# A change to a kernel

A Trainium2 kernel in Tile. Each change is traced through the code before it is run; then its result is given, and at the end why.

## The inputs

From the reference program:

~~~python
D_MODEL = 1024
BATCH = 1
SEQ = 1024
DEPTH = 1
GLA_HEADS = 4
GLA_KEY_DIM = D_MODEL // 2
GLA_VALUE_DIM = D_MODEL
GLA_HEAD_K = GLA_KEY_DIM // GLA_HEADS
GLA_HEAD_V = GLA_VALUE_DIM // GLA_HEADS
GATE_RANK = 16
GATE_NORMALIZER = 16.0
CHUNK = 64
POOL_GROUPS = 4
POOL_WIDTH = D_MODEL // 2
POOL_GROUP_W = POOL_WIDTH // POOL_GROUPS
POOL_OUT_GROUP_W = D_MODEL // POOL_GROUPS
POOL_WINDOWS = (2, 4, 8, 16)
N_BRANCHES = 2
D_FF = -(-8 * D_MODEL // (3 * 256)) * 256
IN_WIDTH = 2 * GLA_KEY_DIM + 2 * GLA_VALUE_DIM + 2 * GATE_RANK + POOL_WIDTH + N_BRANCHES * D_MODEL
EPS = 1e-6
ML_HEADS = 4
ML_QK = 64
ML_V = 128
ML_CONV = 4
ML_CHUNK = 64
MLA_HEADS = 8
MLA_NOPE = 64
MLA_ROPE = 32
MLA_V = 64
MLA_Q_RANK = 256
MLA_KV_RANK = 128
ROPE_THETA = 10000.0
Q_BLOCK = 128
D_FF_2 = 4 * D_MODEL
ML_WIDTH = ML_HEADS * ML_V
MLA_WIDTH = MLA_HEADS * MLA_V
MIX_WIDTH = ML_WIDTH + MLA_WIDTH
QK_COLS = 2 * ML_HEADS * ML_QK
GATE_COLS = 2 * ML_HEADS
_drawn_inputs = setup_inputs
def setup_inputs(seed=0):
    out = dict(first_inputs(seed))
    for name, value in second_inputs(seed + 1).items():
        if name != "x":
            out[name + "_2"] = value
    return out
def setup_inputs(seed=0):
    import zlib
    import numpy as np
    out = dict(_drawn_inputs(seed))
    spreads = {}
    factors = {'b_decay_fwd': 3.6,
     'b_decay_bwd': 3.493,
     'conv_b_2': 23.009,
     'q_norm_2': 6.955,
     'kv_norm_2': 4.3,
     'ml_head_norm_2': 8.0}
    for name, (base, spread) in spreads.items():
        noise = np.random.default_rng([zlib.crc32(name.encode()), seed]).standard_normal(out[name].shape)
        drawn = base * np.exp(spread * noise) if base else spread * noise
        out[name] = jnp.asarray(drawn.astype(out[name].dtype))
    for name, factor in factors.items():
        out[name] = (out[name] * factor).astype(out[name].dtype)
    return out
~~~

## The kernel

This version passes the check below. Parts that the changes do not touch are left out, as marked.

~~~python
from contextlib import ExitStack
import numpy as np
import concourse.bass as bass
import concourse.tile as tile
from concourse import mybir
from concourse._compat import with_exitstack
from concourse.masks import make_identity
F32 = mybir.dt.float32
F32R = mybir.dt.float32r
BF16 = mybir.dt.bfloat16
I32 = mybir.dt.int32
AF = mybir.ActivationFunctionType
ALU = mybir.AluOpType
AX = mybir.AxisListType
PSUM = bass.MemoryType.PSUM
DRAM = bass.MemoryType.DRAM
P = 128
S = 1024
D = 1024
NT = S // P
KD = D // P
HALF = 512
EPS = 1e-6
# ... lines 24 to 30 stand in the diff
FF = 2816
FF2 = 4096
@with_exitstack
def tile_blocks(ctx, tc, A, out):
    nc = tc.nc
    act, dve, pool, pe, dma = nc.scalar, nc.vector, nc.gpsimd, nc.tensor, nc.sync
    def open_pool(es, name, bufs=1, **kw):
        return es.enter_context(tc.tile_pool(name=name, bufs=bufs, reuse_waits="tile", **kw))
    uid = [0]
    def nm(base):
        uid[0] += 1
        return f"{base}{uid[0]}"
    def f(ap):
        return ap.bitcast(F32)
    const = ctx.enter_context(tc.tile_pool(name="const", bufs=1))
    up = ctx.enter_context(tc.tile_pool(name="up", bufs=1))
# ... lines 47 to 50 left out
    def open_w(nraw=0):
        es = ExitStack()
        W.update(b=open_pool(es, nm("wb")), nraw=nraw, es=es, turn=[])
    def w_either(shape, dtype, n):
        if not W["turn"]:
            W["turn"] = [0, 1, 1, 0]
        return (W["b"] if W["turn"].pop(0) else wa).tile(shape, dtype, tag="w", name=nm(n), bufs=3)
# ... lines 58 to 67 left out
    ident = const.tile([P, P], F32, name="ident")
    make_identity(nc, ident)
    mhalf = const.tile([P, 8], F32, name="mhalf")
    pool.memset(mhalf, -0.5)
    def split(hl_hi, hl_lo, src):
        act.copy(out=hl_hi, in_=src)
        dve.tensor_sub(out=hl_lo, in0=src, in1=hl_hi)
# ... lines 75 to 85 left out
    def wview(w, k0, kn, c0, cn):
        return w[k0 * P:(k0 + kn) * P, c0:c0 + cn].rearrange("(k p) n -> p k n", p=P)
# ... lines 88 to 100 left out
    def panel(src, c0):
        return load_w([wview(src, 0, KD, c0, P)], KD)
    def fm_psum(w, X, half):
        ps = psum_big("psf")
        mm3(ps, [((w[:, 0, k], w[:, 1, k]), act_k(X, k, half)) for k in range(KD)])
        return ps
    def tok_weights(src, segs, a=4, place=None):
        return [load_w([wview(src, a * kg, a, c0, cn) for c0, cn in segs], a, place) for kg in range(KD // a)]
    def tok_psum(ps, X, t, ws):
        a = KD // len(ws)
        mm3(ps, [(act_tok(X, k, t), (ws[k // a][:, 0, k % a, :], ws[k // a][:, 1, k % a, :])) for k in range(KD)])
    def rstd_of(ss, n, width, out, tmp):
        dve.tensor_scalar(out=tmp, in0=ss, scalar1=1.0 / n, scalar2=EPS, op0=ALU.mult, op1=ALU.add)
        pool.tensor_tensor(out=out, in0=tmp, in1=mhalf[:, 0:width], op=ALU.pow)
    def norm_rows(tp, x, g, dst, junk):
        st = tp.tile([P, 4], F32, tag="st", name=nm("st"), bufs=4)
        act.activation(out=junk, in_=x, func=AF.Square, accum_out=st[:, 0:1])
        rstd_of(st[:, 0:1], D, 1, st[:, 2:3], st[:, 1:2])
        dve.scalar_tensor_tensor(out=dst, in0=x, scalar=st[:, 2:3], in1=g, op0=ALU.mult, op1=ALU.mult)
    def norm_add(tp, x, g, res, cuts=1, eng=pool):
        st = tp.tile([P, 4], F32, tag="st", name=nm("st"), bufs=4)
        xg = tp.tile([P, D], F32, tag="xn", name=nm("xg"), bufs=2)
        n = D // cuts
        cc = [slice(i * n, (i + 1) * n) for i in range(cuts)]
        for i, c in enumerate(cc):
            junk = tp.tile([P, D], BF16, tag="junk", name=nm("junk"), bufs=1)
            act.activation(out=junk[:, c], in_=x[:, c], func=AF.Square, accum_out=st[:, i:i + 1])
            eng.tensor_mul(out=xg[:, c], in0=x[:, c], in1=g[:, c])
        if cuts > 1:
            dve.tensor_add(out=st[:, 0:1], in0=st[:, 0:1], in1=st[:, 1:2])
        rstd_of(st[:, 0:1], D, 1, st[:, 2:3], st[:, 3:4])
        for c in cc:
            dve.scalar_tensor_tensor(out=res[:, c], in0=xg[:, c], scalar=st[:, 2:3], in1=res[:, c], op0=ALU.mult, op1=ALU.add)
            yield c
    def to_fm(pst, tag, xn, X, t):
        half, o = t // 4, (t % 4) * P
        for g in range(2):
            ps = pst.tile([P, 4, P], F32, tag=tag, name=nm("pt"))
            for j in range(4):
                k = 4 * g + j
                pe.transpose(ps[:, j, :], xn[:, k * P:(k + 1) * P], ident)
            d = X[g][half]
            split(d[:, :, 0, o:o + P], d[:, :, 1, o:o + P], ps)
    def bcast_row(tp_, src, n, tag, bufs=1):
        t = tp_.tile([P, n], F32, tag=tag, name=nm(tag), bufs=bufs)
        dma.dma_start(out=t, in_=src.partition_broadcast(P))
# ... lines 147 to 176 left out
        dma.dma_start(out=xt, in_=x_tok[t * P:(t + 1) * P, :])
# ... lines 178 to 181 left out
    def proj_v_tile(h, ws, t):
        if t == 0:
            v_un[h] = up.tile([P, NT, 2, 256], F32R, tag="u", name=nm("v"), bufs=6)
# ... lines 185 to 194 left out
    wlr_raw = za.tile([P, KD, 32], F32, name="wlr_raw")
    wlr = za.tile([P, 2, KD, 3, 32], F32R, name="wlr")
# ... lines 197 to 200 left out
    def decay_weights():
        for i, n in enumerate(("b_decay_fwd", "b_decay_bwd")):
            dma.dma_start(out=bdec[:, i, :], in_=A[n][0].rearrange("(h p) -> p h", p=P))
        dma.dma_start(out=wlr_raw, in_=wview(w_in, 0, KD, 3072, 32))
        for i in range(3):
            act.copy(out=wlr[:, 0, :, i], in_=wlr_raw)
# ... lines 207 to 213 left out
    for t in range(NT):
        xt = xts.pop(t)
        if t + 3 < NT:
# ... lines 217 to 223 left out
        if t % 4 == 3:
            hf = t // 4
            c = slice(hf * HALF, (hf + 1) * HALF)
            ps = ps0.tile([P, 512], F32, tag="z", name=nm("pl"))
            mm3(ps[0:96], [((wlr[:, 0, k].rearrange("p a b -> p (a b)"), wlr[:, 1, k].rearrange("p a b -> p (a b)")), act_k(hT, k, hf)) for k in range(KD)])
            act.copy(out=lrT[:, c], in_=ps[0:96])
            dve.tensor_sub(out=lrT[32:64, c], in0=ps[32:64], in1=lrT[32:64, c])
    act.copy(out=wst, in_=wraw)
# ... lines 232 to 234 left out
    for h0 in range(0, GH, 2):
# ... lines 236 to 238 left out
        for i, (h, d) in enumerate(items):
            e, a = e4[:, i], a4[:, i]
            for hf in range(2):
                c = slice(hf * HALF, (hf + 1) * HALF)
                ps = ps0.tile([P, 512], F32, tag="z", name=nm("psz"))
                pe.matmul(ps, wst[:, d, h * P:(h + 1) * P], lrT[:, c], start=True, stop=True)
                act.activation(out=e[:, c], in_=ps, func=AF.Abs, bias=bdec[:, d, h:h + 1])
                dve.tensor_scalar(out=a[:, c], in0=ps, scalar1=bdec[:, d, h:h + 1], scalar2=0.0, op0=ALU.add, op1=ALU.min)
        act.activation(out=e4, in_=e4, func=AF.Exp, scale=-1.0)
        act.activation(out=e4, in_=e4, func=AF.Ln, bias=1.0)
        for i, (h, d) in enumerate(items):
            e, a = e4[:, i], a4[:, i]
            pool.tensor_sub(out=a, in0=a, in1=e)
            if d == 0:
                dve.tensor_tensor_scan(out=e, data0=cmask[:, 0:S], data1=a, initial=0.0, op0=ALU.mult, op1=ALU.add)
            else:
                dve.tensor_tensor_scan(out=e[:, ::-1], data0=cmask[:, 1:S + 1][:, ::-1], data1=a[:, ::-1], initial=0.0, op0=ALU.mult, op1=ALU.add)
            dma.dma_start(out=p_scr[d, h], in_=e)
    q_t, k_t = {}, {}
    def proj_qk(h):
        for d_, c0, tag, sc in ((q_t, 0, "q", float(P) ** -0.5), (k_t, 512, "k", 1.0)):
            w = panel(w_in, c0 + h * P)
            t = ga_.tile([P, S], F32, tag=tag, name=nm(tag), bufs=2)
            for hf in range(2):
                ps = fm_psum(w, hT, hf)
                act.activation(out=t[:, hf * HALF:(hf + 1) * HALF], in_=ps, func=AF.Copy, scale=sc)
                d_[h] = t
                yield
    def proj_head(h):
        yield from proj_qk(h)
        if h > 0:
            ws = v_weights(h)
            for t in range(NT):
                proj_v_tile(h, ws, t)
                yield
    def gate_panel(i):
# ... lines 275 to 277 left out
        for hf in range(2):
            ps = fm_psum(w, hT, hf)
            tt = ga_.tile([P, HALF], F32, tag="tg", name=nm("tg"), bufs=2)
            act.activation(out=tt, in_=ps, func=AF.Tanh, scale=0.5)
# ... lines 282 to 293 left out
        for _ in proj_head(h):
# ... lines 295 to 301 left out
        dma.dma_start(out=pv, in_=p_scr[d, h][:, c])
# ... lines 303 to 337 left out
        ps = psm.tile([P, 512], F32, tag="tr", name=nm("pk"))
# ... lines 339 to 356 left out
    def gla_group(i):
# ... lines 358 to 363 left out
        for j in ((0, 1) if d == 0 else (1, 0)):
            t = 2 * g + j
            v = v_un[h][:, t]
            S_prev, st = state.get((h, d), (None, None))
            sc = psm.tile([P, 512], F32, tag="sc", name=nm("sc"))
# ... lines 369 to 380 left out
            if d == 1:
                s_ = gp.tile([P, P], F32, tag="sb", name=nm("sb"), bufs=8)
# ... lines 383 to 385 left out
                if st is not None:
                    po = psm.tile([P, 512], F32, tag="o", name=nm("po"))
                    mm3(po[:, 0:256], [inter(qhl, j, st)])
                    o_ = gp.tile([P, 256], F32, tag="ob", name=nm("ob"), bufs=7)
                    act.copy(out=o_, in_=po[:, 0:256])
                    ob[h, t] = o_
            else:
                s_ = sb.pop((h, t))
                act.copy(out=s_[0:64, 64:128], in_=sc[0:64, 64:128])
                dve.copy_predicated(s_[0:64, 0:64], selu[0:64, 0:64], sc[0:64, 0:64])
                dve.copy_predicated(s_[64:128, 64:128], selu[64:128, 64:128], sc[64:128, 128:192])
                sh = gp.tile([P, 2, P], F32R, tag="sh", name=nm("sh"), bufs=2)
                act.copy(out=sh[:, 0], in_=s_)
                pool.tensor_sub(out=sh[:, 1], in0=s_, in1=sh[:, 0])
                po = psm.tile([P, 512], F32, tag="o", name=nm("po"))
                prs = [((sh[:, 0], sh[:, 1]), (v[:, 0], v[:, 1]))]
                if st is not None:
                    prs.insert(0, inter(qhl, j, st))
                mm3(po[:, 0:256], prs)
                gla_out(h, t, po, ob.pop((h, t), None))
    ostage = {}
    def gla_out(h, t, po, o_b):
        o_ = gp.tile([P, 256], F32, tag="on", name=nm("on"), bufs=2)
        if o_b is None:
            act.copy(out=o_, in_=po[:, 0:256])
        else:
            dve.tensor_add(out=o_, in0=po[:, 0:256], in1=o_b)
        st = gp.tile([P, 4], F32, tag="gst", name=nm("gst"), bufs=4)
        jk = gp.tile([P, 256], BF16, tag="gj", name=nm("gj"), bufs=1)
        act.activation(out=jk, in_=o_, func=AF.Square, accum_out=st[:, 0:1])
        rstd_of(st[:, 0:1], 256, 1, st[:, 2:3], st[:, 1:2])
        act.activation(out=o_, in_=o_, func=AF.Copy, scale=st[:, 2:3])
        ps = psm.tile([P, 512], F32, tag="tr", name=nm("pon"))
        for j in range(2):
            pe.transpose(ps[:, j * P:(j + 1) * P], o_[:, j * P:(j + 1) * P], ident)
# ... lines 421 to 423 left out
        act.copy(out=os_[:, :, (t % 2) * P:(t % 2 + 1) * P], in_=ps[:, 0:256].rearrange("p (j s) -> p j s", j=2))
# ... lines 425 to 427 left out
    for h in range(GH):
        if 0 < h < GH - 1:
            for _ in proj_head(h + 1):
                pass
        for _ in range(PANELS[h]):
            i = next(n_panels)
            for _ in (gate_panel(i) if i < 16 else r_panel(i - 16)):
                pass
        with tc.high_priority(offset=GLA_AHEAD):
# ... lines 437 to 439 left out
    ps2 = open_pool(ctx, "ps2", bufs=2, space=PSUM)
    def psum_y(n):
        return ps2.tile([P, 512], F32, tag="y", name=nm(n), bufs=2)
# ... lines 443 to 446 left out
    dma.dma_start(out=gn, in_=A["gla_norm"][0].rearrange("(k p) -> p k", p=P))
    dve.tensor_scalar(out=gn, in0=gn, scalar1=0.5, scalar2=None, op0=ALU.mult)
    psc = const.tile([P, 8], F32, name="psc")
    dma.dma_start(out=psc, in_=A["pool_scale"][0].rearrange("(k p) -> p k", p=P))
    edge = pp.tile([P, 4, 2, 8], F32, name="edge")
    dma.dma_start(out=edge, in_=A["pool_edge"].rearrange("g s e -> (g s e)").partition_broadcast(P))
    og = [[sbuf_u("og") for h in range(2)], [None, None]]
    wpr = pp.tile([P, 4, 256], F32, tag="pd", name="wpr", bufs=2)
    dma.dma_start(out=wpr, in_=A["w_pool_group"][0].rearrange("g k n -> k g n"))
    wpool = pp.tile([P, 2, 4, 256], F32R, name="wpool")
    split(wpool[:, 0], wpool[:, 1], wpr)
    def pool_group(g):
# ... lines 459 to 464 left out
        for hf in range(2):
            ps = fm_psum(w, hT, hf)
            act.copy(out=u[:, 8 + hf * HALF:8 + (hf + 1) * HALF], in_=ps)
        n = S + win - 1
        src, o = u, 8 - hw
        step = 1
        while step < win:
            n -= step
            dst = pp.tile([P, S + 16], F32, tag="pd", name=nm("pd"), bufs=2)
            dve.tensor_add(out=dst[:, 0:n], in0=src[:, o:o + n], in1=src[:, o + step:o + step + n])
            src, o = dst, 0
            step *= 2
        dve.tensor_mul(out=src[:, 0:8], in0=src[:, 0:8], in1=edge[:, g, 0, :])
        dve.tensor_mul(out=src[:, S - 8:S], in0=src[:, S - 8:S], in1=edge[:, g, 1, :])
        dve.scalar_tensor_tensor(out=src[:, 0:S], in0=src[:, 0:S], scalar=1.0 / win, in1=u[:, 8:8 + S], op0=ALU.mult, op1=ALU.subtract)
        pl = pp.tile([P, 2, S], F32R, tag="pl", name=nm("pl"), bufs=1)
        split(pl[:, 0], pl[:, 1], src[:, 0:S])
        return pl
    def pool_out(g, pl):
        for e in range(2):
# ... lines 485 to 487 left out
            pool.tensor_scalar(out=tb, in0=tb, scalar1=1.0, scalar2=psc[:, j:j + 1], op0=ALU.add, op1=ALU.mult)
            for hf in range(2):
                c = slice(hf * HALF, (hf + 1) * HALF)
                ps = psum_y("psp")
# ... lines 492 to 494 left out
    def gate_r(j):
        if j >= N_SR:
            w = panel(w_in, 2048 + j * P)
        on = tpp.tile([P, S], F32, tag="on", name=nm("on"), bufs=2)
        dma.dma_start(out=on, in_=on_scr[j * P:(j + 1) * P, :])
        for hf in range(2):
            c = slice(hf * HALF, (hf + 1) * HALF)
# ... lines 502 to 504 left out
            else:
                ps = fm_psum(w, hT, hf)
                act.activation(out=tt, in_=ps, func=AF.Tanh, scale=0.5)
                dve.scalar_tensor_tensor(out=tt, in0=tt, scalar=1.0, in1=ps, op0=ALU.add, op1=ALU.mult)
            dve.scalar_tensor_tensor(out=tt, in0=on[:, c], scalar=gn[:, j:j + 1], in1=tt, op0=ALU.mult, op1=ALU.mult)
# ... lines 510 to 522 left out
    for j in range(8):
        w = panel(A["w_branch_gla"][0], j * P)
        ta = tpp.tile([P, S], F32, tag="on", name=nm("ta"), bufs=2)
        dma.dma_start(out=ta, in_=ta_scr[j * P:(j + 1) * P, :])
        yb = ogp.tile([P, S], F32, tag="yb", name=nm("yb"), bufs=2)
        dma.dma_start(out=yb, in_=yb_scr[j * P:(j + 1) * P, :])
        for hf in range(2):
            c = slice(hf * HALF, (hf + 1) * HALF)
            ps = fm_psum(w, og, hf)
            dve.scalar_tensor_tensor(out=ta[:, c], in0=ta[:, c], scalar=1.0, in1=ps, op0=ALU.add, op1=ALU.mult)
            pool.tensor_add(out=ta[:, c], in0=ta[:, c], in1=yb[:, c])
            o_ = mg[j // 4][hf]
            act.activation(out=o_[:, j % 4, 0], in_=ta[:, c], func=AF.Copy, scale=0.5)
            dve.scalar_tensor_tensor(out=o_[:, j % 4, 1], in0=ta[:, c], scalar=0.5, in1=f(o_[:, j % 4, 0]), op0=ALU.mult, op1=ALU.subtract)
# ... lines 537 to 545 left out
    for t in range(NT):
        xt = xps[t // 4].tile([P, D], F32, tag="x1", name=nm("x1"), bufs=4)
        dma.dma_start(out=xt, in_=x_tok[t * P:(t + 1) * P, :])
        x1.append(xt)
    g_ffn = bcast_row(tpp, A["norm_ffn"], D, "gb")
    h2 = {}
    def out_proj(src, X, fn, last, ws=None):
# ... lines 553 to 556 left out
        for qd in range(2):
            ws = ws or tok_weights(src, [(qd * 256, 256)])
            for t in range(NT):
                quarter(qd, ws, t)
            ws = None
        wl = [tok_weights(src, [(qd * 256, 256)]) for qd in (2, 3)]
        stages = len(last)
        for t in range(NT + stages - 1):
            if t < NT:
                quarter(2, wl[0], t)
                quarter(3, wl[1], t)
            for k in range(stages):
                if 0 <= t - k < NT:
                    last[k](t - k)
    def add_x1(qd, t, ps):
        c = slice(qd * 256, (qd + 1) * 256)
        dve.tensor_add(out=x1[t][:, c], in0=x1[t][:, c], in1=ps)
    def to_blocks(xn, B, t):
        if t == 0:
            B.update(B11=sbuf_u("b11"), B21=sbuf_u("b21"))
        if t == 4:
            B.update(B22=sbuf_u("b22"), T=up.tile([P, KD, HALF], F32, tag="u", name=nm("T"), bufs=6))
        o = (t % 4) * P
        c = slice(o, o + P)
        for g in range(2):
            ps = ps2.tile([P, 4, P], F32, tag="tr", name=nm("pt"))
            for j in range(4):
                k = 4 * g + j
                pe.transpose(ps[:, j, :], xn[:, k * P:(k + 1) * P], ident)
# ... lines 586 to 596 left out
        dma.dma_start(out=x1_scr[t * P:(t + 1) * P, :], in_=x1[t])
# ... lines 598 to 600 left out
    dma.dma_start(out=ropec, in_=A["rope_c"])
    posi = tpp.tile([P, S], I32, tag="cy", name="posi", bufs=2)
    dma.dma_start(out=posi, in_=A["positions_2"].partition_broadcast(P))
# ... lines 604 to 606 left out
    dve.tensor_scalar(out=ang, in0=ang, scalar1=ropec[:, 0:1], scalar2=None, op0=ALU.mult)
# ... lines 608 to 615 left out
    for big in (4096.0, 1.0):
        ph = 0.0 if big > 1 else ropec[:, 1:2]
        dve.tensor_scalar(out=nn, in0=ang, scalar1=1.0 / (two_pi * big), scalar2=ph, op0=ALU.mult, op1=ALU.add)
        dve.tensor_scalar(out=nn, in0=nn, scalar1=MAGIC, scalar2=None, op0=ALU.add)
        dve.tensor_scalar(out=nn, in0=nn, scalar1=MAGIC, scalar2=None, op0=ALU.subtract)
        for c_ in (cw1, cw2, cw3):
            dve.scalar_tensor_tensor(out=ang, in0=nn, scalar=-c_ * big, in1=ang, op0=ALU.mult, op1=ALU.add)
# ... lines 623 to 625 left out
    dve.tensor_scalar(out=ang, in0=ang, scalar1=ropec[:, 3:4], scalar2=None, op0=ALU.mult)
    dve.memset(ang[0:64], 1.0)
    dma.dma_start(out=rope_scr, in_=ang)
    out_proj(A["w_out"][0], mg, add_x1, (norm_x1, lambda t: to_blocks(xns.pop(t), h2, t)), ws_out)
    tp.close()
    PRE = 4
    UNITS = (("P1", "P2"), ("P5", "P6"), ("P3", "P7"), ("P4",))
    def wide_in(src, cols, B, consume, side):
        es = ExitStack()
        fa = open_pool(es, nm("fa"), side=side)
        fi = open_pool(es, nm("fi"))
        fi4 = open_pool(es, nm("fi4"), side="right")
        raws, ts, X = {}, {}, {}
        def tmp(tag, bufs):
            return (fa if tag == "t" else fi).tile([P, HALF], F32, tag=tag, name=nm(tag), bufs=bufs)
# ... lines 641 to 647 stand in the diff
            for T, k in ((T1, 0), (T2, 4)):
                for j in range(4):
                    c = slice(j * P, (j + 1) * P)
                    split(T[:, :, 0, c], T[:, :, 1, c], Tf[:, k:k + 4, c])
            T3 = fi4.tile([P, 4, 2, HALF], F32R, name=nm("T3"))
            t4s = []
            for j in range(4):
                c = slice(j * P, (j + 1) * P)
                t3 = fi.tile([P, 4, P], F32, tag="c", name=nm("tf"), bufs=4)
                t4 = fi.tile([P, 4, P], F32, tag="g", name=nm("tf"), bufs=8)
                pool.tensor_sub(out=t3, in0=Tf[:, 4:8, c], in1=b11[:, :, 0, c])
                dve.tensor_sub(out=t3, in0=t3, in1=b11[:, :, 1, c])
                split(T3[:, :, 0, c], T3[:, :, 1, c], t3)
                pool.tensor_sub(out=t4, in0=b21[:, :, 0, c], in1=Tf[:, 4:8, c])
                dve.tensor_add(out=t4, in0=t4, in1=b21[:, :, 1, c])
                t4s.append(t4)
            T4 = sbuf_u("T4")
            for j in range(4):
                c = slice(j * P, (j + 1) * P)
                split(T4[:, :, 0, c], T4[:, :, 1, c], t4s[j])
            X.update(P1=b11, P2=b21, P3=b22, P4=T4, P5=T1, P6=T2, P7=T3)
        sums = {}
        def operands(i, u):
            raw = raws[i]
            a11, a12, a21, a22 = (raw[:, 4 * k:4 * k + 4, m * P:(m + 1) * P] for m, k in ((0, 0), (0, 1), (1, 0), (1, 1)))
            n = 4 * len(UNITS[u])
            if u in (1, 2):
                v = fi.tile([P, KD, P], F32, tag="s", name=nm("s"), bufs=2)
# ... lines 676 to 679 left out
                else:
                    pool.tensor_sub(out=v[:, 0:4], in0=a12, in1=sums.pop(i)[:, 4:8])
# ... lines 682 to 684 left out
            W["turn"] = [(i + u + (u > 0 and i < PRE)) % 2]
# ... lines 686 to 688 left out
        def product(i, p, w, e):
# ... lines 690 to 693 left out
            if p == "P1" or p == "P5":
                t = ts[p, i] = tmp("t", 7)
                act.copy(out=t, in_=ps)
# ... lines 697 to 722 left out
        seq = [(i, 0) for i in range(PRE)] + [(i, u) for i in range(len(cols)) for u in range(4) if u or i >= PRE]
        ops = {}
        LEAD = 2
        for n in range(len(seq) + LEAD):
            if n == PRE:
                combos()
            if n < len(seq):
                i, u = seq[n]
                if i not in raws:
                    load(i)
                if u == 2 and i + 1 < len(cols) and i + 1 not in raws:
                    load(i + 1)
                ops[i, u] = operands(i, u)
            if n >= LEAD:
                i, u = seq[n - LEAD]
                w = ops.pop((i, u))
# ... lines 739 to 771 left out
    def ffn_in(i, m, hf, c, tmp):
        if i % 2 == 0:
            g_ = tmp("g", 8)
            act.activation(out=g_, in_=c, func=AF.Tanh, scale=0.5)
            dve.scalar_tensor_tensor(out=g_, in0=g_, scalar=1.0, in1=c, op0=ALU.add, op1=ALU.mult)
            gts_[m, hf] = g_
        else:
            g_ = gts_.pop((m, hf))
            dve.scalar_tensor_tensor(out=g_, in0=g_, scalar=0.5, in1=c, op0=ALU.mult, op1=ALU.mult)
            spill_hidden(f_scr, fl_scr, FF // 256, i // 2, m, hf, g_, blocks_.setdefault(i // 2, {}), tmp)
    wide_in(A["w_ffn_in"][0], [c0 + 256 * i for i in range(FF // 256) for c0 in (0, FF)], h2, ffn_in, "left")
    def wide_out(src, scr, last_scr, n_tiles, groups, turns, init, tail):
        eo, el = ExitStack(), ExitStack()
        accb = open_pool(eo, nm("accb"), side="right")
        XB = accb.tile([P, 4, D], F32, name=nm("XB"))
        acc = open_pool(eo, nm("acc"), side="right")
        XA = acc.tile([P, 4, D], F32, name=nm("XA"))
        accl = open_pool(el, nm("accl"), side="right")
        a7 = accl.tile([P, 4, HALF], F32, name=nm("a7"))
        lo_, hi_ = slice(0, HALF), slice(HALF, D)
# ... lines 792 to 795 left out
        def rows(j, n, e):
            t = raw_tile([P, n, D], F32, "or")
            dma.dma_start(out=t, in_=src[2 * j * P:2 * (j + n) * P, :].rearrange("(k e p) n -> e p k n", e=2, p=P)[e])
            return t
        G = {}
        def operand(gi, p, si):
# ... lines 802 to 809 left out
            if gi == 0 and p in ("P1", "P5"):
                if si == 0:
                    W["turn"] = list(turns[0][p])
                    G["a", p] = factor(j, sum(groups[0]), lambda s_: raw_tile(s_, F32, "ar"))
                o_ = j - subs[gi][0][0]
                a = G["a", p][:, o_:o_ + q]
            else:
                a = factor(j, q, lambda s_: accl.tile(s_, F32, tag="ar", name=nm("ar"), bufs=4))
# ... lines 818 to 843 left out
        def product(gi, p, si, w):
            q = subs[gi][si][1]
            end = si == len(subs[gi]) - 1
            if si == 0:
                open_ps["now"] = [psum_big("pw") if banks[0] % 2 == 0 else psum_y("pw") if t % 2 else
                                  ps2.tile([P, 512], F32, tag="tr", name=nm("pw"), bufs=2) for t in range(4)]
                banks[0] += 1
            for t in range(4):
                c = slice(t * P, (t + 1) * P)
# ... lines 853 to 861 left out
                with tc.high_priority(offset=OUT_AHEAD):
                    if gi == 0 and not (init is not None and p in ("P2", "P3", "P4")):
                        act.copy(out=d, in_=ps)
# ... lines 865 to 868 left out
        def final(j):
# ... lines 870 to 877 left out
            else:
# ... lines 879 to 881 left out
                dma.dma_start(out=r, in_=src[(kf + 2 * j) * P:(kf + 2 * j + 2) * P, :].rearrange("(k p) n -> p k n", p=P))
# ... lines 883 to 889 left out
        for n in range(len(prep)):
            if n == 2 and init is not None:
# ... lines 892 to 894 left out
            if prep[n][0] is None:
# ... lines 896 to 902 left out
            if 0 <= n - LEAD < len(seq):
                product(*seq[n - LEAD], ops.pop(seq[n - LEAD]))
        x22 = []
        if init is not None:
# ... lines 907 to 909 left out
        for n in range(len(prep) - LEAD, len(seq)):
            product(*seq[n], ops.pop(seq[n]))
        for t in range(4):
            a2, a3, a4, a5 = XA[:, t, lo_], XA[:, t, hi_], XB[:, t, lo_], XB[:, t, hi_]
            pool.tensor_add(out=a2, in0=a2, in1=a1[:, t])
# ... lines 915 to 920 left out
            if init is not None:
# ... lines 922 to 924 left out
        for t in range(NT):
            x = (XA, XB)[t // 4][:, t % 4]
            o = slice((t % 4) * P, (t % 4 + 1) * P)
            for e in range(2):
                c = slice(e * HALF, (e + 1) * HALF)
                ps = psum_y("py")
# ... lines 931 to 937 left out
    def ffn_tail():
        es1 = ExitStack()
        fp = open_pool(es1, "fp", side="right")
        g_fin = bcast_row(fp, A["norm_final"].unsqueeze(0), D, "gb", 2)
        g_pre = bcast_row(fp, A["norm_pre_mix_2"], D, "gb", 2)
        def ffn_last(t, x1):
# ... lines 944 to 950 left out
            to_fm(ps2, "tr", x1, aT, t)
# ... lines 952 to 961 left out
    dma.dma_start(out=bg, in_=A["b_gates_2"].partition_broadcast(P))
    gts = vpl.tile([P, NT, 8], F32, name="gts")
    qn_b = bcast_row(c2, A["q_norm_2"], 256, "qnb")
    kvn_b = bcast_row(c2, A["kv_norm_2"], 128, "kvnb")
    def small_norm(src, n, g, dst):
        jk = c2.tile([P, 256], BF16, tag="sj", name=nm("sj"), bufs=1)
        st = c2.tile([P, 4], F32, tag="st", name=nm("st"), bufs=4)
        act.activation(out=jk[:, 0:n], in_=src, func=AF.Square, accum_out=st[:, 0:1])
        rstd_of(st[:, 0:1], n, 1, st[:, 2:3], st[:, 1:2])
        dve.scalar_tensor_tensor(out=dst, in0=src, scalar=st[:, 2:3], in1=g, op0=ALU.mult, op1=ALU.mult)
    def fn_gates(t, ps):
# ... lines 973 to 976 left out
        act.copy(out=cn[:, 128:192], in_=ps[:, 136:200])
        dma.dma_start(out=cn_scr[t * P:(t + 1) * P, 256:448], in_=cn)
    va = []
    for t in range(NT):
        v_ = vpl.tile([P, 4, 130], F32, tag="va", name=nm("va"), bufs=8)
        pool.memset(v_[:, :, 128:130], 1.0)
        va.append(v_)
    def fn_v(e, t, ps):
        act.copy(out=va[t][:, 2 * e:2 * e + 2, 0:128], in_=ps[:, 0:256].rearrange("p (h d) -> p h d", h=2))
    ws = tok_weights(w_in2, [(512, 256), (1536, 8), (1800, 128), (1928, 32), (1944, 16), (1928, 16)], 2)
    for t in range(NT):
# ... lines 988 to 991 left out
    logf = vpl.tile([P, NT, 4], F32, name="logf")
    lg2 = vpl.tile([P, NT, 4], F32, name="lg2")
    act.activation(out=logf, in_=gts[:, :, 4:8], func=AF.Abs)
    act.activation(out=logf, in_=logf, func=AF.Exp, scale=-1.0)
# ... lines 996 to 1003 left out
    cols = vpl.tile([P, NT, 20], F32, name="cols")
    mprev = m0
    for t in range(NT):
        pt = ps2.tile([P, 512], F32, tag="tr", name=nm("pg"))
        pe.transpose(pt[0:4, 0:P], gts[:, t, 0:4], ident)
        pe.transpose(pt[0:4, P:2 * P], logf[:, t, :], ident)
# ... lines 1010 to 1012 left out
        dve.tensor_tensor_scan(out=b_, data0=ro[:, 0, :], data1=pt[0:4, P:2 * P], initial=0.0, op0=ALU.mult, op1=ALU.add)
# ... lines 1014 to 1016 left out
        dve.tensor_scalar(out=rw[:, 2, :], in0=M_, scalar1=-1.0, scalar2=mprev, op0=ALU.mult, op1=ALU.add)
        dve.tensor_scalar(out=rw[:, 3, :], in0=rw[:, 0, :], scalar1=M_[:, P - 1:P], scalar2=None, op0=ALU.subtract)
        mprev = rw[:, 1, P - 1:P]
        pc = ps2.tile([P, 512], F32, tag="tr", name=nm("pc"))
        for i in range(5):
            pe.transpose(pc[:, 4 * i:4 * i + 4], rw[:, i, :], ident[0:4, 0:4])
        dve.tensor_copy(out=cols[:, t, :], in_=pc[:, 0:20])
    act.activation(out=cols[:, :, 4:8], in_=cols[:, :, 4:8], func=AF.Exp, scale=-1.0)
    act.activation(out=cols[:, :, 12:16], in_=cols[:, :, 12:16], func=AF.Exp)
# ... lines 1026 to 1028 left out
        dma.dma_start(out=cw_t[:, :, i], in_=A["conv_w_2"][0, i].rearrange("(j p) -> p j", p=P))
    dma.dma_start(out=cb_t, in_=A["conv_b_2"][0].rearrange("(j p) -> p j", p=P))
    mqk = up.tile([P, 2, 2, S], F32, tag="u", name="mqk", bufs=6)
    for j in range(4):
# ... lines 1033 to 1038 left out
        for hf in range(2):
            ps = fm_psum(w, aT, hf)
            act.copy(out=xpd[:, 3 + hf * HALF:3 + (hf + 1) * HALF], in_=ps)
        y_ = cp.tile([P, S], F32, tag="cy", name=nm("cy"), bufs=1)
        dve.tensor_scalar(out=y_, in0=xpd[:, 3:3 + S], scalar1=cw_t[:, j, 3:4], scalar2=cb_t[:, j:j + 1], op0=ALU.mult, op1=ALU.add)
        for i in range(3):
            dve.scalar_tensor_tensor(out=y_, in0=xpd[:, i:i + S], scalar=cw_t[:, j, i:i + 1], in1=y_, op0=ALU.mult, op1=ALU.add)
        z_ = xpd[:, 0:S]
        act.activation(out=z_, in_=y_, func=AF.Tanh, scale=0.5)
        dve.scalar_tensor_tensor(out=z_, in0=z_, scalar=1.0, in1=y_, op0=ALU.add, op1=ALU.mult)
        act.activation(out=mqk[:, j // 2, j % 2], in_=z_, func=AF.Copy, scale=0.5 if j < 2 else 0.0625)
    for t in range(NT):
# ... lines 1051 to 1054 left out
    mla = open_pool(ml, "mla", side="right")
    W["es"].close()
    open_w(2)
    at = ExitStack()
    ap0 = open_pool(at, "ap0")
    mlp_ = open_pool(ml, "mlp", side="right")
    hnb = bcast_row(mla, A["ml_head_norm_2"], 512, "hnb")
    dve.tensor_scalar(out=hnb, in0=hnb, scalar1=0.5, scalar2=None, op0=ALU.mult)
# ... lines 1063 to 1066 left out
    def fill_cq():
        ws = fill_weights(1544)
        for t in range(NT):
# ... lines 1070 to 1075 left out
    def fill_gate(e):
        ws = fill_weights(1024 + 256 * e)
        for t in range(NT):
# ... lines 1079 to 1081 left out
            act.activation(out=to, in_=ps[:, 0:256], func=AF.Tanh, scale=0.5)
# ... lines 1083 to 1085 left out
    dma.dma_start(out=rt, in_=rope_scr)
    dup = ap0.tile([P, P], F32, name="dup")
    dma.dma_start(out=dup, in_=A["dup_c"])
    at_t = {}
    def att_latents():
# ... lines 1091 to 1096 left out
        dma.dma_start(out=wkr, in_=A["w_ukv_2"][0].rearrange("p (h x d) -> p h x d", h=8, x=2))
        for x_ in range(2):
            act.copy(out=wkv[:, 0, x_], in_=wkr[:, :, x_, :])
            dve.tensor_sub(out=wkv[:, 1, x_], in0=wkr[:, :, x_, :], in1=wkv[:, 0, x_])
        for t in range(NT):
            c = slice(t * P, (t + 1) * P)
# ... lines 1103 to 1108 left out
            for i, o in enumerate((0, 128, 256, 320)):
                pe.transpose(pt[:, i, :], cn[:, o:o + P], ident)
            act.copy(out=ckT[:, 0, c], in_=pt[:, 2, :])
            dve.tensor_sub(out=ckT[:, 1, c], in0=pt[:, 2, :], in1=ckT[:, 0, c])
            dve.tensor_mul(out=krp[64:128, t % 2 * P:(t % 2 + 1) * P], in0=pt[64:128, 3, :], in1=rt[64:128, c])
            act.copy(out=cqT[:, :, 0, c], in_=pt[:, 0:2, :])
            dve.tensor_sub(out=cqT[:, :, 1, c], in0=pt[:, 0:2, :], in1=cqT[:, :, 0, c])
            if t % 2 == 1:
                c = slice((t - 1) * P, (t + 1) * P)
                ps = psum_big("pkr")[:, 0:256]
                pe.matmul(ps, dup[64:128], krp[64:128], start=True, stop=True)
                act.copy(out=kT3[64:128, 0, c], in_=ps[64:128])
                dve.tensor_sub(out=kT3[64:128, 1, c], in0=ps[64:128], in1=kT3[64:128, 0, c])
            yield
    def att_values():
        ckT, kT3, wkv = (at_t[n] for n in ("ckT", "kT3", "wkv"))
        kT2 = up.tile([P, 2, 2, S], F32R, tag="u", name="kT2", bufs=6)
        Vt = [up.tile([P, 4, 2, HALF], F32R, tag="u", name=nm("Vt"), bufs=6) for _ in range(2)]
        at_t.update(kT2=kT2, Vt=Vt)
        for i in range(2):
            for hf in range(2):
                c = slice(hf * HALF, (hf + 1) * HALF)
                pool.tensor_copy(out=kT2[64:128, i, :, c], in_=kT3[64:128, :, c])
        for t in range(NT):
            c = slice(t * P, (t + 1) * P)
            ps = psum_big("pv")
            mm3(ps, [((ckT[:, 0, c], ckT[:, 1, c]), (wkv[:, 0, 1].rearrange("p h d -> p (h d)"), wkv[:, 1, 1].rearrange("p h d -> p (h d)")))])
            vt = Vt[t // 4].rearrange("p t l n -> p t (l n)")[:, t % 4, :].rearrange("p (a e l d) -> p a e l d", a=4, e=2, l=2)
            ps4 = ps.rearrange("p (a e d) -> p a e d", a=4, e=2)
            for e in range(2):
                act.copy(out=vt[:, :, e, e, :], in_=ps4[:, :, e, :])
                dve.tensor_sub(out=vt[:, :, e, 1 - e, :], in0=ps4[:, :, e, :], in1=vt[:, :, e, e, :])
            yield
    def all_units():
        yield from fill_cq()
        lat = att_latents()
        for _ in fill_gate(0):
            yield
            next(lat)
        yield from fill_gate(1)
# ... lines 1149 to 1175 stand in the diff
            r = slice(64 * b2, 64 * b2 + 64)
            for j in range(2):
# ... lines 1178 to 1203 stand in the diff
                pe.matmul(kv[:, 0:260], kw[:, h0:h0 + 2].rearrange("p a b -> p (a b)"), va[t][:, h0:h0 + 2].rearrange("p a b -> p (a b)"), start=True, stop=True)
                for h2_ in range(2):
                    r = slice(64 * h2_, 64 * h2_ + 64)
                    if C_ is None:
# ... lines 1208 to 1221 stand in the diff
        dve.tensor_mul(out=st[:, 8:12], in0=st[:, 8:12], in1=st[:, 4:8])
        rstd_of(st[:, 8:12], 128, 4, st[:, 12:16], st[:, 4:8])
# ... lines 1224 to 1238 stand in the diff
    fw.close()
    ap_ = open_pool(at, "ap", side="right")
    apb = open_pool(at, "apb", side="right")
    maskb = ap_.tile([P, P], BF16, name="maskb")
    idb = ap_.tile([P, P], BF16, name="idb")
    pool.memset(maskb, 0.0)
    pool.affine_select(out=maskb, in_=maskb, pattern=[[-1, P]], compare_op=ALU.is_ge, fill=-1e30, base=0, channel_multiplier=1)
    dve.tensor_copy(out=idb, in_=ident)
    cqT, ckT, kT2, wkv, Vt = (at_t[n] for n in ("cqT", "ckT", "kT2", "wkv", "Vt"))
    def V(t, h):
        return Vt[t // 4].rearrange("p t l n -> p t (l n)")[:, t % 4, h * P:(h + 1) * P]
    for h in range(2):
        mixT[1][h] = sbuf_u("mixT")
    asc = 96.0 ** -0.5
    wq3 = A["w_uq_2"][0].rearrange("(k p) n -> p k n", p=P)
    def att_q(h):
# ... lines 1255 to 1258 left out
        act.activation(out=wq[:, 0], in_=wr, func=AF.Copy, scale=asc)
        dve.scalar_tensor_tensor(out=wq[:, 1], in0=wr, scalar=asc, in1=f(wq[:, 0]), op0=ALU.mult, op1=ALU.subtract)
        qT = ap_.tile([P, 2, S], F32R, tag="qT", name=nm("qT"), bufs=2)
        for hf in range(2):
            c = slice(hf * HALF, (hf + 1) * HALF)
            ps = psum_y("pq")
# ... lines 1265 to 1267 left out
            act.copy(out=qT[:, 0, c], in_=qf)
            pool.tensor_sub(out=qT[:, 1, c], in0=qf, in1=qT[:, 0, c])
        return qT
    def att_rows(qT, kT, t, sums, pr):
        n = (t + 1) * P
        c = slice(t * P, (t + 1) * P)
        st = ap_.tile([P, 2], F32, tag="ast", name=nm("ast"), bufs=4)
        pcs = []
        for i, k0 in enumerate(range(0, n, HALF)):
# ... lines 1277 to 1284 left out
            dve.tensor_reduce(out=st[:, i:i + 1], in_=ps[:, 0:kn], axis=AX.X, op=ALU.max, negate=True)
            pcs.append((ps, k0, kn))
        if len(pcs) > 1:
            dve.tensor_tensor(out=st[:, 0:1], in0=st[:, 0:1], in1=st[:, 1:2], op=ALU.min)
        for i, (ps, k0, kn) in enumerate(pcs):
            act.activation(out=pr[:, k0:k0 + kn], in_=ps[:, 0:kn], func=AF.Exp, bias=st[:, 0:1], accum_out=sums[:, t, i:i + 1])
    kTs = [at_t["kT3"], kT2[:, 0], kT2[:, 1]]
    def att_keys(hp):
        for hf in range(2):
            c = slice(hf * HALF, (hf + 1) * HALF)
            ps = psum_y("pkn")
            mm3(ps, [((wkv[:, 0, 0, 2 * hp:2 * hp + 2].rearrange("p h d -> p (h d)"), wkv[:, 1, 0, 2 * hp:2 * hp + 2].rearrange("p h d -> p (h d)")), (ckT[:, 0, c], ckT[:, 1, c]))])
            for i in range(2):
                pi = ps[64 * i:64 * i + 64]
                kT = kTs[(2 * hp + i) % 3]
                act.copy(out=kT[0:64, 0, c], in_=pi)
                dve.tensor_sub(out=kT[0:64, 1, c], in0=pi, in1=kT[0:64, 0, c])
    qTs, sums_, hvs, prs_, PTs = {}, {}, {}, {}, {}
    def att_head(h):
        if h == 0:
            qTs[h] = att_q(h)
        if h % 2 == 0:
            att_keys(h // 2)
            sums_[h // 2] = apb.tile([P, 2, NT, 2], F32, tag="sums", name=nm("sums"), bufs=2)
# ... lines 1309 to 1315 left out
    def att_b(h, t):
        b = t // 2
        if t % 2 == 0:
            PTs[h, b] = [apb.tile([P, 4, 2, 256], F32R, tag="PT", name=nm("PT"), bufs=3) for _ in range(1 + b // 2)]
        PT, pr = PTs[h, b], prs_.pop((h, t))
        o = (t % 2) * P
        for g in range((t + 4) // 4):
            m = min(4, t + 1 - 4 * g)
            pt = ps2.tile([P, 4, P], F32, tag="tr", name=nm("ppt"))
            for j in range(m):
                pe.transpose(pt[:, j, :], pr[:, (4 * g + j) * P:(4 * g + j + 1) * P], ident)
            act.copy(out=PT[g][:, 0:m, 0, o:o + P], in_=pt[:, 0:m])
            dve.tensor_sub(out=PT[g][:, 0:m, 1, o:o + P], in0=pt[:, 0:m], in1=PT[g][:, 0:m, 0, o:o + P])
    def att_c(h, b):
        PT = PTs.pop((h, b))
# ... lines 1331 to 1334 left out
        po = psum_y("ppv")
# ... lines 1336 to 1340 left out
        r, r2 = slice(64 * e, 64 * e + 64), slice(64 - 64 * e, 128 - 64 * e)
        c = slice(b * 256, (b + 1) * 256)
        act.copy(out=hv[r, c], in_=po[r2, 0:256])
        dve.tensor_add(out=hv[r, c], in0=po[r, 0:256], in1=hv[r, c])
    Rs = {}
    def att_recip(hp, t0, tn):
# ... lines 1347 to 1350 left out
        pt = ps2.tile([P, 4, P], F32, tag="tr", name=nm("prs"))
        pe.transpose(pt[0:2 * tn, 0, :], rs.rearrange("p e t -> p (e t)"), ident)
        rr = apb.tile([2 * tn, P], F32, tag="rr", name=nm("rr"), bufs=2)
        act.copy(out=rr, in_=pt[0:2 * tn, 0, :])
        c = slice(t0 * P, (t0 + tn) * P)
# ... lines 1356 to 1359 left out
        for e in range(2):
            dma.dma_start(out=Rs[hp][64 * e:64 * e + 64, c], in_=r_scr[hp, e:e + 1, c].broadcast_to([64, tn * P]))
    def att_norm(hp, hf):
        hv, R = hvs[hp], Rs[hp]
        c = slice(hf * HALF, (hf + 1) * HALF)
        pool.tensor_mul(out=hv[:, c], in0=hv[:, c], in1=R[:, c])
        d_ = mixT[1][hf]
        act.copy(out=d_[:, hp, 0], in_=hv[:, c])
# ... lines 1368 to 1373 left out
    def mix_h(t):
# ... lines 1375 to 1379 left out
        pt = psum_y("pmt").rearrange("p (a b) -> p a b", a=4)
        for h in range(4):
            pe.transpose(pt[:, h, :], hm[:, 0, h * P:(h + 1) * P], ident)
# ... lines 1383 to 1386 left out
    rows = [(h, t) for h in range(8) for t in range(NT)]
# ... lines 1388 to 1424 left out
    y = [yps[t // 4].tile([P, D], F32, tag="y", name=nm("y"), bufs=4) for t in range(NT)]
# ... lines 1426 to 1428 left out
    def put_mix(qd, t, ps):
        act.copy(out=y[t][:, qd * 256:(qd + 1) * 256], in_=ps)
    x3s = {}
    def norm_mix(t):
        x2 = tpp.tile([P, D], F32, tag="xr", name=nm("xr"), bufs=3)
        dma.dma_start(out=x2, in_=x2_scr[t * P:(t + 1) * P, :])
        for _ in norm_add(tpp, y[t], g_pm, x2):
            pass
        dma.dma_start(out=x3_scr[t * P:(t + 1) * P, :], in_=x2)
        x3s[t] = x2
    def norm_mlp(t):
        norm_rows(tpp, x3s.pop(t), g_pl, y[t], y[t])
# ... lines 1441 to 1449 left out
    def mlp_tail():
# ... lines 1451 to 1453 left out
        def mlp_last(t, y):
            x3 = fp.tile([P, D], F32, tag="x3", name=nm("x3"), bufs=2)
            dma.dma_start(out=x3, in_=x3_scr[t * P:(t + 1) * P, :])
            end = t == NT - 1
# ... lines 1458 to 1507 left out
~~~

## The check

Each version is built for the chip and then run in the instruction-level simulator with its race detector on. The run must end, and the outputs must be finite and agree with the reference within bounds. A version can fail by a data race, a semaphore race, a deadlock, NaN or inf, wrong values, a read of memory that it has not written, or a refusal by the build. The simulator fills memory that was never written with NaN and refuses most reads of bytes that still belong to an earlier tile. Tile gives a tile its slot at its first write; tiles of one tag take their slots in the order in which the code first writes them, while other ready work may be reordered; a deadlock over slots is found when the kernel is built. The race detector takes semaphore waits and drains, with what follows from them, as order. Queue order serves between TensorE's matmuls and transposes, except in the row-tile case below; on another engine it does not order a compute instruction's write after an earlier compute instruction's read, whatever the distance. It also counts as data races, when nothing orders them, two engines on one PSUM bank and 32-partition quadrant, reads included; two matmuls from different row tiles of one tiling mode into one bank and quadrant; and two Pool instructions in which different Q7 cores both read or both write the same 16 partitions, the cores being counted from each operand's start partition. A wait on an engine's compute instruction covers its earlier compute instructions. Most reads of SBUF or PSUM bytes last written under another tensor's name are refused, padding included.

## Change 1, to the kernel above

~~~diff
--- before.py
+++ after.py
@@ -24,7 +24,6 @@
 GH = 4
 PANELS = (4, 3, 3, 8)
 GLA_AHEAD = 800
-ML_AHEAD = 400
 OUT_AHEAD = 300
 FW = 3
 N_SR = sum(PANELS) - 16
@@ -641,7 +640,7 @@
         def load(i):
             W["turn"] = [i % 2]
             raws[i] = raw_tile([P, KD, 256], F32, "raw")
-            dma.dma_start(out=raws[i], in_=wview(src, 0, KD, cols[i], 256))
+            (dma if i < PRE else act).dma_start(out=raws[i], in_=wview(src, 0, KD, cols[i], 256))
         def combos():
             b11, b21, b22, Tf = B["B11"], B["B21"], B["B22"], B["T"]
             T1, T2 = sbuf_u("T1"), sbuf_u("T2")
@@ -1149,27 +1148,33 @@
         next(lat, None)
         yield from att_values()
     units = all_units()
-    per_chunk = [8, 8, 6, 3, 2, 2, 2, 2]
     mixT = [[None, None], [None, None]]
-    C_ = None
     mq, mk = mqk[:, 0], mqk[:, 1]
-    def ml_chunk(t, C_):
+    mbs, wbs, kws, Cs = {}, {}, {}, {-1: None}
+    def ml_rows(t):
         c = slice(t * P, (t + 1) * P)
-        mb = mla.tile([P, 4, P], F32, tag="mb", name=nm("mb"), bufs=2)
+        mb = mbs[t] = mla.tile([P, 4, P], F32, tag="mb", name=nm("mb"), bufs=3)
         pm = psum_big("pmr")
         for h in range(4):
-            pe.matmul(pm[:, h * P:(h + 1) * P], cols[:, t, 16 + h:17 + h].broadcast_to([P, P]), ident, start=True, stop=True)
-        wb = mla.tile([P, 2, P], F32, tag="wb", name=nm("wb"), bufs=2)
+            pe.transpose(pm[:, h * P:(h + 1) * P], cols[:, t, 16 + h:17 + h].broadcast_to([P, P]), ident)
         pw_ = psum_big("pwr")
-        for j in range(2):
-            for e in range(2):
-                h = 2 * j + e
-                pe.matmul(pw_[64 * e:64 * e + 64, j * P:(j + 1) * P], cols[:, t, 8 + h:9 + h].broadcast_to([P, 64]), ident, start=True, stop=True)
-        act.activation(out=wb, in_=pw_[:, 0:256].rearrange("p (a s) -> p a s", a=2), func=AF.Exp)
+        for h in range(4):
+            pe.matmul(pw_[64 * (h % 2):64 * (h % 2) + 64, h // 2 * P:(h // 2 + 1) * P], cols[:, t, 8 + h:9 + h].broadcast_to([P, 64]), ident, start=True, stop=True)
+        if t < NT - 1:
+            for p2 in range(2):
+                pe.transpose(pw_[:, (2 + p2) * P:(3 + p2) * P], mk[:, p2, c], ident)
         for h in range(4):
             dve.tensor_scalar(out=mb[:, h, :], in0=pm[:, h * P:(h + 1) * P], scalar1=cols[:, t, h:h + 1], scalar2=0.0, op0=ALU.subtract, op1=ALU.max)
         act.activation(out=mb, in_=mb, func=AF.Exp, scale=-1.0)
         pool.tensor_mul(out=mb, in0=mb, in1=selm.unsqueeze(1).broadcast_to([P, 4, P]))
+        wb = wbs[t] = mla.tile([P, 2, P], F32, tag="wb", name=nm("wb"), bufs=2)
+        act.activation(out=wb, in_=pw_[:, 0:256].rearrange("p (a s) -> p a s", a=2), func=AF.Exp)
+        if t < NT - 1:
+            kw = kws[t] = mla.tile([P, 4, 64], F32, tag="kw", name=nm("mkw"), bufs=2)
+            dve.tensor_tensor(out=kw, in0=pw_[:, 256:512].rearrange("p (h d) -> p h d", h=4), in1=cols[:, t, 12:16].unsqueeze(2).broadcast_to([P, 4, 64]), op=ALU.mult)
+    def ml_scores(t):
+        c = slice(t * P, (t + 1) * P)
+        mb, wb, C_ = mbs[t], wbs.pop(t), Cs[t - 1]
         mb4 = mb.rearrange("p (a b) s -> p a b s", b=2)
         for b2 in range(2):
             sc = psum_y("msc")
@@ -1178,26 +1183,11 @@
                 pe.matmul(sc[:, j * P:(j + 1) * P], mk[r, j, c], mq[r, j, c], start=True, stop=True)
             dve.tensor_mul(out=mb4[:, :, b2, :], in0=sc[:, 0:256].rearrange("p (h s) -> p h s", h=2), in1=mb4[:, :, b2, :])
         if C_ is not None:
-            qw = mlp_.tile([P, 2, P], F32, tag="qw", name=nm("mqw"), bufs=2)
+            qw = qws[t] = mlp_.tile([P, 2, P], F32, tag="qw", name=nm("mqw"), bufs=2)
             pool.tensor_mul(out=qw, in0=mq[:, :, c], in1=wb)
-        nums = []
-        for h2_ in range(2):
-            nu = ps2.tile([P, 512], F32, tag="tr", name=nm("mnu"), bufs=2)
-            for p2 in range(2):
-                r = slice(64 * h2_, 64 * h2_ + 64)
-                o = nu[:, p2 * 130:p2 * 130 + 130]
-                pe.matmul(o, mb4[:, p2, h2_, :], va[t][:, 2 * p2 + h2_], start=True, stop=C_ is None)
-                if C_ is not None:
-                    pe.matmul(o, qw[r, p2], C_[r, p2], start=False, stop=True)
-            nums.append(nu)
         if t < NT - 1:
-            kp = psum_y("mkp")
-            for p2 in range(2):
-                pe.transpose(kp[:, p2 * P:(p2 + 1) * P], mk[:, p2, c], ident)
-            kw = mla.tile([P, 4, 64], F32, tag="kw", name=nm("mkw"), bufs=2)
-            for h in range(4):
-                act.activation(out=kw[:, h], in_=kp[:, h * 64:(h + 1) * 64], func=AF.Copy, scale=cols[:, t, 12 + h:13 + h])
-            Cn = mla.tile([P, 2, 130], F32, tag="C", name=nm("mC"), bufs=2)
+            kw = kws.pop(t)
+            Cn = Cs[t] = mla.tile([P, 2, 130], F32, tag="C", name=nm("mC"), bufs=3)
             for p2 in range(2):
                 kv = psum_y("mkv")
                 h0 = 2 * p2
@@ -1208,14 +1198,26 @@
                         act.copy(out=Cn[r, p2], in_=kv[r, h2_ * 130:h2_ * 130 + 130])
                     else:
                         dve.scalar_tensor_tensor(out=Cn[r, p2], in0=C_[r, p2], scalar=wb[r, p2, P - 1:P], in1=kv[r, h2_ * 130:h2_ * 130 + 130], op0=ALU.mult, op1=ALU.add)
-            C_ = Cn
+    qws = {}
+    def ml_out(t):
+        mb, C_, qw = mbs.pop(t), Cs.pop(t - 1), qws.pop(t, None)
+        nums = mlp_.tile([P, 4, 130], F32, tag="nu", name=nm("nu"), bufs=2)
+        n4 = nums.rearrange("p (a b) e -> p a b e", b=2)
+        for h2_ in range(2):
+            nu = ps2.tile([P, 512], F32, tag="tr", name=nm("mnu"), bufs=2)
+            r = slice(64 * h2_, 64 * h2_ + 64)
+            for p2 in range(2):
+                h = 2 * p2 + h2_
+                o = nu[:, p2 * 130:p2 * 130 + 130]
+                pe.matmul(o, mb[:, h, :], va[t][:, h], start=True, stop=C_ is None)
+                if C_ is not None:
+                    pe.matmul(o, qw[r, p2], C_[r, p2], start=False, stop=True)
+            act.copy(out=n4[:, :, h2_], in_=nu[:, 0:260].rearrange("p (h e) -> p h e", h=2))
         st = mlp_.tile([P, 16], F32, tag="mst", name=nm("mst"), bufs=2)
         jk = mlp_.tile([P, P], BF16, tag="mj", name=nm("mj"), bufs=1)
-        for b2 in range(2):
-            n3 = nums[b2][:, 0:260].rearrange("p (h e) -> p h e", h=2)
-            act.activation(out=st[:, b2:b2 + 3:2], in_=n3[:, :, 128], func=AF.Abs)
-            for a2 in range(2):
-                act.activation(out=jk, in_=n3[:, a2, 0:128], func=AF.Square, accum_out=st[:, 4 + 2 * a2 + b2:5 + 2 * a2 + b2])
+        act.activation(out=st[:, 0:4], in_=nums[:, :, 128], func=AF.Abs)
+        for h in range(4):
+            act.activation(out=jk, in_=nums[:, h, 0:128], func=AF.Square, accum_out=st[:, 4 + h:5 + h])
         dve.tensor_max(st[:, 0:4], st[:, 0:4], cols[:, t, 4:8])
         dve.reciprocal(out=st[:, 0:4], in_=st[:, 0:4])
         dve.tensor_mul(out=st[:, 8:12], in0=st[:, 0:4], in1=st[:, 0:4])
@@ -1224,15 +1226,14 @@
         dve.tensor_mul(out=st[:, 8:12], in0=st[:, 12:16], in1=st[:, 0:4])
         hn = mlp_.tile([P, 512], F32, tag="hn", name=nm("hn"), bufs=1)
         for h in range(4):
-            dve.scalar_tensor_tensor(out=hn[:, h * P:(h + 1) * P], in0=nums[h % 2][:, (h // 2) * 130:(h // 2) * 130 + 128],
+            dve.scalar_tensor_tensor(out=hn[:, h * P:(h + 1) * P], in0=nums[:, h, 0:128],
                                      scalar=st[:, 8 + h:9 + h], in1=hnb[:, h * P:(h + 1) * P], op0=ALU.mult, op1=ALU.mult)
         dma.dma_start(out=h_scr[t * P:(t + 1) * P, :], in_=hn)
-        return C_
-    for t in range(NT):
-        for _ in range(per_chunk[t]):
+    for s_ in range(NT + 2):
+        for part, t in ((ml_out, s_ - 2), (ml_scores, s_ - 1), (ml_rows, s_)):
+            if 0 <= t < NT:
+                part(t)
             next(units, None)
-        with tc.high_priority(offset=ML_AHEAD):
-            C_ = ml_chunk(t, C_)
     for _ in units:
         pass
     ml.close()
~~~

### Trace

1. The diff, hunk by hunk.
- Hunk 1 removes the constant `ML_AHEAD`.
- Hunk 2: the `raw` panel load in `wide_in` issues from `act` when `i >= PRE`.
- Hunk 3 drops `per_chunk` and opens `ml_rows(t)`. Tag `mb` goes from 2 to 3 bufs. The writes of `pm` become `pe.transpose` with a broadcast input. `pw_` also takes the `mk` transposes in columns 256:512. `wb` and `kw` are made here, `kw` by one `dve.tensor_tensor`. `ml_scores(t)` begins.
- Hunk 4: `qw` is kept in `qws`, the `nu` matmuls and `kp` leave, tag `C` goes to 3 bufs.
- Hunk 5: `ml_out(t)` holds the `nu` matmuls (tag `tr`, 2 bufs) and copies them to a new SBUF tile `nums` [P,4,130], tag `nu`, 2 bufs.
- Hunk 6: `hn` reads `nums`. The driver runs 10 steps of (out, scores, rows), one `next(units)` after each part, without `high_priority`.

2. Hunks 1 and 2. The only printed use of `ML_AHEAD` is removed in hunk 6. The Trainium skill, "DMA: Bandwidth & Descriptors", states that SP and ACT both issue plain hardware-generated DMAs, and that a cast or accumulate needs GpSimd. `raws[i]` is F32 and the weight is fp32, so no cast arises. Does the ACT queue block on a slot? `load(i + 1)` may wait for a `w` slot whose readers are splits of earlier operands. Those readers come earlier in the code than the load, and tiles of the tag are still first written in the same order. Tile places the trigger once the slot is released, so no cycle forms. The body of `raw_tile` is left out.

3. The driver by hand, NT = 8.
- s_=0: rows(0).
- s_=1: scores(0), rows(1).
- s_=2: out(0), scores(1), rows(2).
- s_=5: out(3), scores(4), rows(5).
- s_=8: out(6), scores(7).
- s_=9: out(7).

Dictionary keys: out(0) pops `Cs[-1]` (None), and scores(0) read it at s_=1. out(1) at s_=3 pops `Cs[0]`, which scores(1) read at s_=2. out(7) pops `Cs[6]`, written by scores(6) at s_=7 and read by scores(7) at s_=8. `kws.pop(t)` and the write of `kws[t]` share the guard `t < NT - 1`. `qws = {}` is bound before the loop runs. No key is missing.

4. SBUF slots.
- `mb[t]` lives from rows(t) at s_=t to out(t) at s_=t+2. At s_=2, out(0) finishes with mb0 before rows(2) writes mb2, so two are live against 3 bufs.
- `wb[t]` and `kw[t]` are last read in scores(t), which precedes rows(t+1): 2 bufs suffice.
- `qw[1]` is written at s_=2 and read by out(1) at s_=3 before scores(2) writes qw2.
- `C[0]` is written at s_=1, read at s_=2 and by out(1) at s_=3; C1 is written at s_=2 and C2 at s_=3 after out(1). Two live, 3 bufs.

Every slot's readers precede its next writer in code order.

5. PSUM slots across `next(units)`. `pm` and `pw_` are read inside rows, `sc` and `kv` inside scores, `nu` inside out through `act.copy(out=n4[:, :, h2_], ...)`. No PSUM tile of a part stays open over a unit. In `att_latents` and `att_values` the printed readers of `pt` and `ps` come before `yield`. The tails of `fill_cq` and `fill_gate` are left out. The loop calls `next(units)` 30 times; the old one called it 8+8+6+3+2+2+2+2 = 33 times. `for _ in units: pass` drains the rest before `ml.close()`.

6. The `pm` transposes. The old line computed lhsT.T @ ident with lhsT[k,m] = cols[k]; the output out[m,n] = cols[n]. The transpose of in[k,m] = cols[k] gives out[m,k] = cols[k], the same values. Output and input are F32, [128,128]. Is the zero-step input legal? The broadcast repeats along the free dim only, partitions come from dim 0, and the skill describes a transpose as a matmul with data as one operand and identity as the other. The builder's own checks on a transpose input are not printed; this remains a risk, with no printed line breaking a stated rule.

7. `pw_` sharing one bank. Old indices: h = 2j+e, rows 64e, columns jP. New: rows 64(h%2), columns (h//2)P, identical. h=0 writes rows 0:64, columns 0:128; h=1 rows 64:128, columns 0:128; h=3 rows 64:128, columns 128:256. The transposes fill 256:384 and 384:512. Do later writes spoil earlier ones? The Trainium skill, "PSUM — Partial Sum Buffer", states that a first matmul clears written-bits and leaves data. Every matmul here has `start=True, stop=True` and nothing accumulates, so the data stand. All six contract over 128 partitions from partition 0, so only column tiles differ and no row-tile conflict arises. The readers are `act.activation(out=wb, in_=pw_[:, 0:256]...)` and the DVE read of `pw_[:, 256:512]`: two engines, one bank, one tile. Tile serialises same-bank pairs of two engines within a tensor, which orders them. At t=7 columns 256:512 are neither written nor read.

8. `kw` values. Old: head h took `kp[:, h*64:(h+1)*64]` times `cols[:, t, 12+h]`. New: `pw_[:, 256:512]` as [P,4,64] times `cols[:, t, 12:16]` broadcast over 64. Transpose p2 sits at offset p2*128 in both, so head h matches. One input is PSUM, one SBUF, shapes agree. `cols[:, :, 12:16]` received its Exp before the loop.

9. `ml_scores`. `wb[r, p2, P - 1:P]` and `C_ = Cs[t - 1]` are the same operands as before; t=0 takes `act.copy(out=Cn[r, p2], ...)`. All four (r, p2) blocks of `Cn` are written. `mb` is multiplied in place by the scores for b2 = 0, 1 before out(t) reads it.

10. `ml_out`. `mb4[:, p2, h2_]` equals `mb[:, 2*p2+h2_]`, which is `mb[:, h, :]`. Per bank: p2=0 start then accumulate on columns 0:130, then p2=1 on 130:260. The first group ends before the second `start=True`, so no partial sum is lost. Row tiles: h2_=0 uses `qw[0:64]`, h2_=1 uses `qw[64:128]`, each into its own `nu` tile. Reuse of a `tr` slot waits for the `act.copy` that reads it. `n4[:, a, h2_]` is `nums[:, 2a+h2_]`, so both copies cover all 4×130 values. `st[:, h]` gets |nums[h,128]|, matching the old `b2:b2+3:2` placement (heads b2, b2+2); squares go to 4+h, the old 4+2·a2+b2. The four writes of `jk` are tracked write-after-write on one tile. `hn` reads `nums[:, h, 0:128]`, equal to the old `nums[h % 2]` block h//2.

11. Space. Added per partition: `mb` 2048 B, `C` 1040 B (1056 if padded), `nums` 2 × 2080 = 4160 B; about 7.2 KB in `mla` and `mlp_`. Other live pools (`ap0` and the weight pools among them) are sized partly in lines left out, so the total cannot be formed. PSUM gains no tag.

12. Weighing. No step found a certain fault: indices, slot lifetimes and values trace equal to the passing version. The riskiest new access is the pair of ACT and DVE reads of the `pw_` bank, closed because both read the single tile from `pw_ = psum_big("pwr")`. Open possibilities, all refusals at build: the 7.2 KB of growth first, then the broadcast input of `pe.transpose`, then a slot cycle in omitted filler code. The forecast is that this version passes.

Verdict before the run: it passes the check (chance of passing: 66 in 100).

### Result

The version passed the check.

## Why change 1 passed

A near version failed with a data race:

~~~text
PsumBankConflict: PSUM bank conflict (core 0): PE WRITE(msc2390_14431) and the earlier PE WRITE(msc2390_14431) both use PSUM bank 4, partitions 0-31, and nothing orders them: the earlier instruction is PE instruction #8239 and engine PE is only synchronized with PE instructions through #8184. PSUM collision: two Tensor Engine matmuls from different row tiles (stationary operands at SBUF partitions 0 and 64, tiling mode 64x128) write the same PSUM bank quadrant (partitions 0-127 and 0-127) without ordering. The PE array runs different row tiles of one tiling mode concurrently; on trn2 this is NRT error 1004 (PSUM_COLLISION) at 4 or more fp32 columns per matmul and silently wrong sums at 1-2 c [cut]
~~~

From that version to this one:

~~~diff
--- before.py
+++ after.py
@@ -1176,9 +1176,11 @@
         c = slice(t * P, (t + 1) * P)
         mb, wb, C_ = mbs[t], wbs.pop(t), Cs[t - 1]
-        sc = psum_y("msc")
-        for h in range(4):
-            r = slice(64 * (h % 2), 64 * (h % 2) + 64)
-            pe.matmul(sc[:, h * P:(h + 1) * P], mk[r, h // 2, c], mq[r, h // 2, c], start=True, stop=True)
-        dve.tensor_mul(out=mb, in0=sc.rearrange("p (h s) -> p h s", h=4), in1=mb)
+        mb4 = mb.rearrange("p (a b) s -> p a b s", b=2)
+        for b2 in range(2):
+            sc = psum_y("msc")
+            r = slice(64 * b2, 64 * b2 + 64)
+            for j in range(2):
+                pe.matmul(sc[:, j * P:(j + 1) * P], mk[r, j, c], mq[r, j, c], start=True, stop=True)
+            dve.tensor_mul(out=mb4[:, :, b2, :], in0=sc[:, 0:256].rearrange("p (h s) -> p h s", h=2), in1=mb4[:, :, b2, :])
         if C_ is not None:
             qw = qws[t] = mlp_.tile([P, 2, P], F32, tag="qw", name=nm("mqw"), bufs=2)
@@ -1201,14 +1203,15 @@
         mb, C_, qw = mbs.pop(t), Cs.pop(t - 1), qws.pop(t, None)
         nums = mlp_.tile([P, 4, 130], F32, tag="nu", name=nm("nu"), bufs=2)
-        for p2 in range(2):
+        n4 = nums.rearrange("p (a b) e -> p a b e", b=2)
+        for h2_ in range(2):
             nu = ps2.tile([P, 512], F32, tag="tr", name=nm("mnu"), bufs=2)
-            for h2_ in range(2):
-                r = slice(64 * h2_, 64 * h2_ + 64)
+            r = slice(64 * h2_, 64 * h2_ + 64)
+            for p2 in range(2):
                 h = 2 * p2 + h2_
-                o = nu[:, h2_ * 130:h2_ * 130 + 130]
+                o = nu[:, p2 * 130:p2 * 130 + 130]
                 pe.matmul(o, mb[:, h, :], va[t][:, h], start=True, stop=C_ is None)
                 if C_ is not None:
                     pe.matmul(o, qw[r, p2], C_[r, p2], start=False, stop=True)
-            act.copy(out=nums[:, 2 * p2:2 * p2 + 2], in_=nu[:, 0:260].rearrange("p (h e) -> p h e", h=2))
+            act.copy(out=n4[:, :, h2_], in_=nu[:, 0:260].rearrange("p (h e) -> p h e", h=2))
         st = mlp_.tile([P, 16], F32, tag="mst", name=nm("mst"), bufs=2)
         jk = mlp_.tile([P, P], BF16, tag="mj", name=nm("mj"), bufs=1)
~~~

The weak place is the PSUM tile `sc` in `ml_scores`, written by the 64-row matmuls `mk[r, j, c], mq[r, j, c]`. The rule is stated in the check's description and repeated by the message: TensorE queue order does not order matmuls from different row tiles of one tiling mode into one bank and quadrant. The Trainium skill, "PSUM — Partial Sum Buffer", agrees: such writes raised error 1004 at four or more fp32 columns, and these write 128.

The near version took one `sc = psum_y("msc")` for four heads with `r = slice(64 * (h % 2), 64 * (h % 2) + 64)`. Head 0 has its stationary operand at partition 0 and head 1 at 64, and both write partitions 0-127 of one bank. The message names one tile, `msc2390_14431`, bank 4, stationary partitions 0 and 64; #8239 is the earlier of the two writes, of a head that the message does not name.

Here `sc = psum_y("msc")` stands inside `for b2 in range(2):`, so each tile sees one row tile, and a reused slot waits for its `dve.tensor_mul`. In `ml_out`, `nu` is likewise taken per `h2_`. The near version's `nu`, taken per `p2`, mixed `qw[0:64]` and `qw[64:128]` in one bank from t=1; that may be the same fault, though the 128-row `mb` matmul of `h2_` = 1 stands between them (not run separately). The pass settles nothing about the chip.

The trace in hindsight. The forecast was right, but its reasons skip the place where the near version broke. Steps 5 and 9 touch `sc` without asking which row tiles write it, and step 12 ranks the two readers of `pw_` as riskiest. Steps 7 and 10 apply the deciding rule, to `pw_` and `nu` only. The 30 and 33 calls of `next(units)` and the 2048, 1040 and 4160 B recount correctly. Steps 2, 5, 6 and 11 rested on lines or builder checks that are not printed; step 2's claim of no slot cycle was partly a guess. The pass settles, for build and simulator, the space growth, the broadcast input of `pe.transpose` and the slot cycle.

To carry over. When loops of 64-row matmuls are moved or regrouped, list for each PSUM tile the start partitions of the stationary operands that write it, context lines included. In one tiling mode, operands at 0 and 64 that write one bank and quadrant need separate tiles, or a wait or an explicit drain between them.
